# A change to a kernel

A Trainium2 kernel in raw Bass. Each change is traced through the code before it is run; then its result is given, and at the end why.

## The inputs

From the reference program:

~~~python
D_MODEL = 1024
BATCH = 1
SEQ = 1024
DEPTH = 1
DEC_BATCH = 8
DEC_SEQ = 16
PAST_LEN = 512
CHUNK = 64
SB_HEADS = 8
SB_HEAD_DIM = 64
SB_WIDTH = SB_HEADS * SB_HEAD_DIM
SB_Q_BLOCK = 128
HG_HEADS = 4
HG_KEY_DIM = 128
HG_VAL_DIM = 128
HG_KEY_WIDTH = HG_HEADS * HG_KEY_DIM
HG_VAL_WIDTH = HG_HEADS * HG_VAL_DIM
HG_BLOCK = 16
NORM_EPS = 1e-6
IN_SIZES = (SB_WIDTH, SB_WIDTH, SB_WIDTH, SB_WIDTH,
            HG_KEY_WIDTH, HG_KEY_WIDTH, HG_VAL_WIDTH, HG_VAL_WIDTH,
            D_MODEL, D_MODEL)
IN_WIDTH = sum(IN_SIZES)
kernel_name = 'stickbreak_hgrn2_streaming_step'
_drawn_inputs = setup_inputs
def setup_inputs(seed: int = 0) -> dict:
    key = jax.random.key(seed)
    ks = jax.random.split(key, 16)
    f32 = jnp.float32
    nrm = lambda k, shape: jax.random.normal(k, shape, f32)
    return {
        'x_prompt': nrm(ks[0], (BATCH, SEQ, D_MODEL)),
        'x_sample': nrm(ks[1], (DEC_BATCH, DEC_SEQ, D_MODEL)),
        'cache_sb_k': nrm(ks[2], (DEPTH, DEC_BATCH, PAST_LEN, SB_HEADS, SB_HEAD_DIM)),
        'cache_sb_v': nrm(ks[3], (DEPTH, DEC_BATCH, PAST_LEN, SB_HEADS, SB_HEAD_DIM)),
        'state_hgrn': 0.5 * nrm(ks[4], (DEPTH, DEC_BATCH, HG_HEADS, HG_KEY_DIM, HG_VAL_DIM)),
        'g_pre': 1.0 + 0.02 * nrm(ks[5], (DEPTH, D_MODEL)),
        'w_in': nrm(ks[6], (DEPTH, D_MODEL, IN_WIDTH)) * D_MODEL ** -0.5,
        'b_gate': 0.02 * nrm(ks[7], (DEPTH, 2 * D_MODEL)),
        'hg_lb_raw': 0.1 * nrm(ks[8], (DEPTH + 1, HG_KEY_WIDTH)),
        'hg_norm_g': 1.0 + 0.02 * nrm(ks[9], (DEPTH, HG_HEADS, HG_VAL_DIM)),
        'w_branch_a': nrm(ks[10], (DEPTH, SB_WIDTH, D_MODEL)) * SB_WIDTH ** -0.5,
        'w_branch_b': nrm(ks[11], (DEPTH, HG_VAL_WIDTH, D_MODEL)) * HG_VAL_WIDTH ** -0.5,
        'w_out': nrm(ks[12], (DEPTH, D_MODEL, D_MODEL)) * D_MODEL ** -0.5,
        'g_post': 1.0 + 0.02 * nrm(ks[13], (DEPTH, D_MODEL)),
    }
def setup_inputs(seed=0):
    import zlib
    import numpy as np
    out = dict(_drawn_inputs(seed))
    spreads = {}
    factors = {}
    for name, (base, spread) in spreads.items():
        noise = np.random.default_rng([zlib.crc32(name.encode()), seed]).standard_normal(out[name].shape)
        drawn = base * np.exp(spread * noise) if base else spread * noise
        out[name] = jnp.asarray(drawn.astype(out[name].dtype))
    for name, factor in factors.items():
        out[name] = (out[name] * factor).astype(out[name].dtype)
    return out
~~~

## The kernel

This version passes the check below. Parts that the changes do not touch are left out, as marked.

~~~python
from contextlib import ExitStack
import numpy as np
import concourse.bass as bass
from concourse import mybir
F32 = mybir.dt.float32
F32R = mybir.dt.float32r
ALU = mybir.AluOpType
ACT = mybir.ActivationFunctionType
P = 128
D = 1024
SEQ, STREAMS, DSEQ, PAST = 1024, 8, 16, 512
TOK = SEQ + STREAMS * DSEQ
WIN = 384
NW = TOK // WIN
KT_N = D // P
# ... lines 16 to 18 left out
NS = 24
PIECES = 3
EPS = 1e-6
BIG = 3.0e38
BLK = 32
NBLK = SEQ // BLK
NT = TOK // P
GATE_G0 = 4 * 2 * PAIRS
OUT_G0 = GATE_G0 + 3 * 8
# ... lines 28 to 46 left out
DIAGS = diagonals_until(NS - 1)
def sums_until(n):
    return sum(STEPS[i][1] > 0 for i in range(n + 1))
SUMS = sums_until(NS - 1)
def spread(weights, total):
    out, acc, done = [], 0.0, 0
    for w in weights:
        acc += w
        upto = int(round(total * acc / sum(weights)))
        out.append(list(range(done, upto)))
        done = upto
    return out
# ... lines 59 to 65 stand in the diff
for _dm in range(3, 8):
    MERGE += [("gate", _dm, 0), ("gate", _dm, 1), ("branch", _dm, 0)]
def gate_window_no(dm, kind, w):
    return 3 * GATE_G0 + 6 * dm + 3 * kind + w
def win_of(g):
    if g < GATE_G0:
        return 3 * g
    if g >= OUT_G0:
        return OUT_W0 + 3 * (g - OUT_G0)
    what, dm, kind = MERGE[g - GATE_G0]
    assert what == "gate"
    return gate_window_no(dm, kind, 0)
GATE_B_SLOT = (8, 7, 6, 8, 7, 8, 7, 8)
def slot_user_before(dm, kind):
# ... lines 80 to 85 stand in the diff
    return divmod(n, 3) if n < 18 else (6 + n % 2, (n - 18) // 2)
def tile_rank(n):
    wd, j, _ = STEPS[n]
    return 4 * wd + 3 - j
# ... lines 90 to 93 left out
SPLITS, SUM_SPLITS = rows_until(NS - 1), sum_rows_until(NS - 1)
SW = PAST + P
# ... lines 96 to 100 left out
def build(nc, xT, wch, ckT, cv, st, c1, c2, yT, okT, ov, osp, oss, spill):
    with ExitStack() as ctx:
# ... lines 103 to 124 left out
        xh, _ = take("xh", [P, KT_N, TOK], F32R)
# ... lines 126 to 137 left out
        stage, slots = [], {}
# ... lines 139 to 144 left out
        qT, kT, zA, v_nat, hq, kb, lf, i_nat, zB = stage
# ... lines 146 to 160 left out
        bm, _ = take("bm", [P, NBLK + STREAMS])
        be, _ = take("be", [P, NBLK + STREAMS])
        gg, _ = take("gg", [P, NBLK + STREAMS])
        em, _ = take("em", [P, STREAMS])
# ... lines 165 to 175 left out
        Es = place("Es", [P, 2, SW])
        CUs = place("CUs", [P, 2, SW])
        As = place("As", [P, 5, 256])
        EK = place("EK", [P, TOK])
        EQ = place("EQ", [P, TOK])
# ... lines 181 to 214 left out
        bank = [ctx.enter_context(nc.psum_tensor(f"bank{i}", [P, 512], F32)) for i in range(8)]
        CH, Z, OB, TB, XB = bank[0:2], bank[2:5], bank[5], bank[6], bank[7]
# ... lines 217 to 221 left out
        ident = cst(C1, k1, "ident")
        bgate, lbraw, hgn, gpre, gpost, eps_col = (cst(C1, k1, n) for n in ("bgate", "lbraw", "hgn", "gpre", "gpost", "eps"))
        negtri, negones, causal, hgmask, hgmask_s, smask, reset, reset_s, rows4, rows8 = (
# ... lines 225 to 248 left out
        s_lf = sem("forget_log")
# ... lines 250 to 283 left out
        s_cs = sem("sample_log_weights")
        s_as = sem("sample_weights")
        s_asm = sem("sample_weights_masked")
        s_ast = sem("sample_weights_turned")
        s_ate = sem("sample_weights_turned_in_sbuf")
# ... lines 289 to 292 left out
        s_scan = sem("decay_scanned")
        s_bmc = sem("block_ends_copied")
        s_A = sem("decay_centred")
        s_ge = sem("block_decay_log")
        s_EX = sem("decay_exp")
# ... lines 298 to 332 left out
        s_mg = sem("merged")
        s_mh = sem("merged_high")
        s_ml = sem("merged_low")
# ... lines 336 to 347 left out
        def need(eng, s, v):
            if v > 0:
                eng.wait_ge(s, v)
# ... lines 351 to 372 left out
        def _(sp):
# ... lines 374 to 395 left out
            for p in range(PAIRS):
# ... lines 397 to 401 left out
                else:
                    sp.wait_ge(s_xlo, NW * 4)
                    sp.wait_ge(s_xsa, NW * 3)
# ... lines 405 to 407 left out
                sp.wait_ge(s_qk, NS * (p + 1))
# ... lines 409 to 411 left out
                sp.dma_start(spill[p, :, 0:SEQ], zA[:, 0:SEQ]).then_inc(s_spA, 16)
# ... lines 413 to 416 left out
                sp.dma_start(spill[p, :, SEQ:TOK], zAs[:, :]).then_inc(s_spA, 16)
# ... lines 418 to 426 left out
                sp.wait_ge(s_ch, NBLK * (p + 1))
                sp.dma_start(osp[p], St[NBLK % 8][:, :]).then_inc(s_so, 16)
# ... lines 429 to 437 left out
            sp.wait_ge(s_spA, 32 * PAIRS)
            sp.wait_ge(s_spB, 16 * PAIRS)
            for t in range(3, 8):
# ... lines 441 to 447 stand in the diff
                    if lo < 6:
                        sp.wait_ge(s_yo, 2 * w + lo // 3 + 1)
                    else:
                        sp.wait_ge(s_yo3, w + 1)
                    r = slice(lo, hi)
                    sp.dma_start(yT[:, r, w * WIN:(w + 1) * WIN], yb[:, r, w * WIN:(w + 1) * WIN]).then_inc(s_out, 16)
            sp.wait_ge(s_out, 16 * 3 * NW)
# ... lines 455 to 459 left out
        def _(pe):
            def product(g, w, q, n=None):
                n = win_of(g) + w if n is None else n
# ... lines 463 to 467 left out
                for m in range(8 * q, 8 * q + 8):
                    k, part = m // 3, m % 3
                    if g == 0 and part == 0:
# ... lines 471 to 479 stand in the diff
                                         start=(m == 0), stop=(m == 23))
                    if m == 23:
                        i.then_inc(s_win, 1)
            def transpose_window(n, idx, src):
                pe.wait_ge(s_ev, n + 1)
                need(pe, s_te, idx)
                for t in range(3):
                    i = nc.tensor.transpose(TB[:, t * P:(t + 1) * P], src[:, t * P:(t + 1) * P], ident)
# ... lines 488 to 515 left out
            for p in range(PAIRS):
# ... lines 517 to 520 left out
                for n in range(B_STEPS):
# ... lines 522 to 536 left out
                    if 2 <= n <= NS + 1:
# ... lines 538 to 540 left out
                        def add(weights, rows, lo):
# ... lines 542 to 588 left out
                for m in range(A_STEPS):
                    if m == 0:
# ... lines 591 to 593 left out
                        for g in range(2):
                            own = qbd[:, 4 * g:4 * g + 4, :, :].rearrange("p i h t -> p (i h t)")
                            i = nc.tensor.matmul(Z[2][:, P * g:P * g + P], own, kTs[:, :], start=True, stop=True)
                        i.then_inc(s_zs, 1)
                        for g in range(2):
                            for r in range(4):
                                q = qbd[:, 4 * g + r, :, :].rearrange("p h t -> p (h t)")
                                i = nc.tensor.matmul(Z[g][32 * r:32 * r + 32, :], q, KT_[:, 4 * g + r, :], start=True, stop=True)
                            i.then_inc(s_zs, 1)
                    if m == 1:
                        for g in range(2):
                            pe.wait_ge(s_asm, 2 * p + g + 1)
                            for j in range(4):
                                nc.tensor.transpose(Z[g][:, P * j:P * j + P], Es[:, g, P * j:P * j + P], ident)
                            nc.tensor.transpose(Z[2][:, P * g:P * g + P], Es[:, g, PAST:SW], ident).then_inc(s_ast, 1)
                    if m == 2:
                        pe.wait_ge(s_gA, 2 * (p + 1))
                        pe.wait_ge(s_ate, p + 1)
                        for g in range(2):
                            nc.tensor.matmul(OB[:, P * g:P * g + P], As[:, 4, P * g:P * g + P], vs[:, :], start=(g == 0), stop=True,
                                             skip_group_check=True)
                        pe.wait_ge(s_kv[1], 16 * (p + 1))
                        for j in (3, 2, 1, 0):
                            for n in range(STREAMS):
                                g, r = divmod(n, 4)
                                i = nc.tensor.matmul(OB[32 * r:32 * r + 32, P * g:P * g + P], As[:, j, 32 * n:32 * n + 32],
                                                     V_[:, n, j, :], start=False, stop=True, skip_group_check=True)
                        i.then_inc(s_os, 1)
                    if m == 3:
                        pe.wait_ge(s_oso, p + 1)
                        for g in range(2):
                            i = nc.tensor.transpose(OB[:, 2 * P + P * g:2 * P + P * g + P], Os[:, P * g:P * g + P], ident)
                        i.then_inc(s_ost, 1)
                    if m >= 3:
                        c = m - 3
                        pieces, mid = A_PIECES[m], len(A_PIECES[m]) // 2
# ... lines 630 to 633 left out
                        if c < NT:
# ... lines 635 to 639 left out
                            nc.tensor.transpose(XB[:, 0:P], lf[:, c * P:(c + 1) * P], ident).then_inc(s_kt, 1)
# ... lines 641 to 647 left out
                        if 1 <= c <= NT:
# ... lines 649 to 653 left out
                            if b < 8:
                                if b >= 2:
                                    pe.wait_ge(s_ch, NBLK * p + 4 * (b - 1))
                                updates = ((Z[b % 2], b % 2),)
                            else:
                                pe.wait_ge(s_ch, NBLK * (p + 1))
# ... lines 660 to 669 left out
                        if 2 <= c <= NT + 1:
# ... lines 671 to 680 left out
                            if b < 8:
                                for s in range(4):
                                    nb = 4 * b + s
                                    if nb:
                                        pe.wait_ge(s_ch, NBLK * p + nb)
# ... lines 686 to 714 left out
            for g in range(GATE_G0 + 4, OUT_G0):
# ... lines 716 to 725 left out
                for w in range(NW):
# ... lines 727 to 729 left out
                    for half, bk in ((0, UA[n % 2]), (1, UB[n % 2])):
                        for m in range(12):
                            t, part = 4 * half + m // 3, m % 3
# ... lines 733 to 761 left out
        def _(act):
# ... lines 763 to 783 left out
            def window_attention(pp, w12):
                c, w = prologue_window(w12) if pp == 0 else divmod(w12, 3)
                n = win_of(8 * pp if pp else 0) + w12
                cols = slice(w * WIN, (w + 1) * WIN)
# ... lines 788 to 813 left out
            def window_recurrence(p, w12):
                c, w = divmod(w12, 3)
                n = win_of(4 + 8 * p) + w12
                cols = slice(w * WIN, (w + 1) * WIN)
# ... lines 818 to 838 left out
            def window_gate(dm, kind, w):
# ... lines 840 to 849 left out
                nc.scalar.activation(s, s, ACT.Exp, scale=-1.0).then_inc(s_sig, 1)
            def gate_slot_free(dm, kind):
                if dm < 2:
                    act.wait_ge(s_qk, NS * PAIRS)
                    act.wait_ge(s_av, NS * PAIRS)
# ... lines 855 to 862 left out
            def gated_high(t):
                act.wait_ge(s_gr[t], 16)
                nc.scalar.activation(gh[:, ROW_OF[t], :], graw[:, ROW_OF[t], :], ACT.Copy).then_inc(s_gh, 1)
# ... lines 866 to 878 left out
            nc.scalar.activation(lbv[:, 1:3, :], lbv[:, 1:3, :], ACT.Exp).then_inc(s_lbe, 1)
            act.wait_ge(s_lb, 6)
            nc.scalar.activation(lbv[:, 4, :], lbv[:, 4, :], ACT.Ln).then_inc(s_lbe, 1)
            for w in range(NW):
                act.wait_ge(s_xms, w + 1)
                need(act, s_xn, KT_N * w)
                nc.scalar.activation(xrs[:, :], Z[w][:, 0:WIN], ACT.Ln, scale=-1.0 / D, bias=eps_col).then_inc(s_xln, 1)
                act.wait_ge(s_xln, w + 1)
                nc.scalar.activation(xrs[:, :], xrs[:, :], ACT.Exp, scale=-0.5).then_inc(s_xrs, 1)
# ... lines 888 to 890 left out
                for r in range(4):
                    act.wait_ge(s_xn, KT_N * w + 2 * r + 2)
                    nc.scalar.activation(xh[:, 2 * r:2 * r + 2, w * WIN:(w + 1) * WIN], xw[w][:, 2 * r:2 * r + 2, :],
                                         ACT.Copy).then_inc(s_xhi, 1)
# ... lines 895 to 907 left out
            for p in range(PAIRS):
                recurrence_over(act, p - 1, norm=False)
                late = []
                for n in range(B_STEPS):
                    if n < NS:
# ... lines 913 to 916 left out
                        nc.scalar.activation(E[n % 3][:, c0:QW], Z[n % 3][:, c0:QW], ACT.Exp).then_inc(s_E, 1)
                        act.wait_ge(s_E, t + 1)
                        nc.scalar.activation(E[n % 3][:, c0:QW], E[n % 3][:, c0:QW], ACT.Ln, bias=1.0).then_inc(s_L, 1)
                    if 2 <= n <= NS + 1:
# ... lines 921 to 926 left out
                        nc.scalar.activation(Aw[m % 2][:, c0:QW], Z[m % 3][:, c0:QW], ACT.Exp).then_inc(s_a, 1)
# ... lines 928 to 935 left out
                for m in range(A_STEPS):
                    if m == 0:
                        parts = [(Es[:, :, PAST:SW], Z[2][:, 0:256].rearrange("r (g c) -> r g c", g=2))]
                        parts += [(Es[:, g, 0:PAST], Z[g][:, :]) for g in range(2)]
                        for r, (e, z) in enumerate(parts):
                            act.wait_ge(s_zs, 3 * p + r + 1)
# ... lines 942 to 947 stand in the diff
                            nc.scalar.activation(Es[:, g, :], CUs[:, g, :], ACT.Exp).then_inc(s_as, 1)
                        for g in range(2):
# ... lines 950 to 961 stand in the diff
                            act.wait_ge(s_kt, NT * p + c + 1)
                            need(act, s_KV, NT * p + c - 1 if c >= 2 else 0)
                            nc.scalar.activation(kendH[c % 2][:, :], XB[:, 0:P], ACT.Copy).then_inc(s_kn, 1)
                        for g in range(3):
                            if c == MS_STEP[g]:
# ... lines 967 to 969 left out
                                nc.scalar.activation(HRS[g][:, 0:n], XB[:, 0:n], ACT.Ln, scale=-1.0 / P, bias=eps_col).then_inc(s_hl, 1)
                                act.wait_ge(s_hl, 3 * p + g + 1)
                                nc.scalar.activation(HRS[g][:, 0:n], HRS[g][:, 0:n], ACT.Exp, scale=-0.5).then_inc(s_hr, 1)
                        if c in OUT_STEP:
                            g = OUT_STEP.index(c)
# ... lines 975 to 977 left out
                            nc.scalar.activation(OC[g][:, 0:n], OB[:, 0:n], ACT.Copy).then_inc(s_oc, 1)
# ... lines 979 to 988 left out
                    if p == PAIRS - 1 and m in RELOAD_STEPS:
                        gated_high(RELOAD_STEPS.index(m))
            for kind in range(2):
                for w in range(NW):
# ... lines 993 to 999 left out
                        gated_high(t)
            for dm in range(3, 8):
                for kind in range(2):
# ... lines 1003 to 1015 stand in the diff
                act.wait_ge(s_yl, w + 1)
                nc.scalar.activation(yrs[w][:, :], yrs[w][:, :], ACT.Exp, scale=-0.5).then_inc(s_yr, 1)
            act.wait_ge(s_u, 24)
            for n in range(3 * KT_N):
# ... lines 1020 to 1024 left out
                nc.scalar.activation(yb[:, k, w * WIN:(w + 1) * WIN], CH[n % 2][:, 0:WIN], ACT.Copy,
                                     scale=gpost[:, k:k + 1]).then_inc(s_ev, 1)
# ... lines 1027 to 1030 left out
        def _(dve):
            V = nc.vector
            def split_weights(g):
# ... lines 1034 to 1037 left out
                V.tensor_tensor(wl[g % 3][:, :, :], wr[g % 3][:, :, :], wh[g % 2][:, :, :].bitcast(F32),
                                ALU.subtract).then_inc(s_wlo, 1)
# ... lines 1040 to 1048 left out
            def low_parts(pp, what):
                dve.wait_ge(s_qkh, 6 * pp + (2, 6)[what])
                if what == 0:
                    for h in range(2):
                        own, other = slice(DH * h, DH * h + DH), slice(DH * (1 - h), DH * (1 - h) + DH)
                        V.tensor_tensor(KS[h][other, :], kT[own, 0:SEQ], KS[h][own, :].bitcast(F32), ALU.subtract).then_inc(s_qkl, 1)
# ... lines 1055 to 1057 left out
                for n, (h, dst) in enumerate(((1, 1), (1, 0), (0, 1), (0, 0))):
                    own, to = slice(DH * h, DH * h + DH), slice(DH * dst, DH * dst + DH)
                    if n >= 2:
                        dve.wait_ge(s_qkl, 6 * pp + 2 + n)
                    V.tensor_tensor(QL[h][to, :], qT[own, 0:SEQ], QS[h][own, :].bitcast(F32), ALU.subtract).then_inc(s_qkl, 1)
            def turn_attention(pp, w12):
                c, w = divmod(w12, 3)
                if c == 2:
                    turned(6 * pp + w, v_nat[:, w * WIN:(w + 1) * WIN], ((s_av, NS * pp), (s_vout, 16 * pp), (s_cp, 5 * pp)))
            def window_recurrence(p, w12):
                c, w = divmod(w12, 3)
                if w == 0:
                    split_weights(4 + 8 * p + c + 1)
            def turn_recurrence(p, w12):
# ... lines 1072 to 1077 stand in the diff
                for b in range(blocks):
                    i = V.scalar_tensor_tensor(imaskL[:, b0 + b, :], i_nat[:, c * P:(c + 1) * P], rows[:, b:b + 1],
                                               imaskH[:, b0 + b, :].bitcast(F32), ALU.mult, ALU.subtract)
                i.then_inc(s_iml, 1)
            def gated_low(t):
                dve.wait_ge(s_gh, t + 1)
                r = graw[:, ROW_OF[t], :]
                V.tensor_tensor(gl[:, ROW_OF[t], :], r, gh[:, ROW_OF[t], :].bitcast(F32), ALU.subtract).then_inc(s_gl, 1)
            for r in range(1, 4):
                dve.wait_ge(s_xsq, r + 1)
                need(dve, s_xsa, r - 1)
                V.tensor_tensor(xsa[0][:, :, :], xsa[0][:, :, :], xsq[r % 2][:, :, :], ALU.add).then_inc(s_xsa, 1)
            dve.wait_ge(s_c, 32)
            V.memset(qbd[:, :, :, :], 0.0).then_inc(s_qz, 1)
            V.tensor_scalar(ngate[:, :], bgate, -1.0, None, ALU.mult)
            V.tensor_tensor(lbv[:, 0, :], lbraw[:, 0:4], lbraw[:, 4:8], ALU.max).then_inc(s_lb, 1)
            dve.wait_ge(s_lb, 1)
            for r in range(2):
                V.tensor_tensor(lbv[:, 1 + r, :], lbraw[:, 4 * r:4 * r + 4], lbv[:, 0, :], ALU.subtract).then_inc(s_lb, 1)
            dve.wait_ge(s_lbe, 1)
            V.tensor_tensor(lbv[:, 3, :], lbv[:, 1, :], lbv[:, 2, :], ALU.add).then_inc(s_lb, 1)
# ... lines 1099 to 1101 left out
            V.tensor_tensor(lbv[:, 4, :], lbv[:, 2, :], lbv[:, 3, :], ALU.mult).then_inc(s_lb, 1)
# ... lines 1103 to 1106 left out
            V.tensor_copy(smask, OB[:, 0:256]).then_inc(s_cr, 1)
            for w in range(NW):
                def low(r):
                    dve.wait_ge(s_xhi, 4 * w + r + 1)
                    t, cols = slice(2 * r, 2 * r + 2), slice(w * WIN, (w + 1) * WIN)
                    V.tensor_tensor(xl[:, t, cols], xw[w][:, t, :], xh[:, t, cols].bitcast(F32), ALU.subtract).then_inc(s_xlo, 1)
                dve.wait_ge(s_xrs, w + 1)
                for k in range(KT_N):
                    V.scalar_tensor_tensor(xw[w][:, k, :], xw[w][:, k, :], gpre[:, k:k + 1], xrs[:, 0:WIN],
                                           ALU.mult, ALU.mult).then_inc(s_xn, 1)
# ... lines 1117 to 1129 left out
            for p in range(PAIRS):
                recurrence_over(dve, p - 1, norm=False)
                late = []
                for n in range(B_STEPS):
                    if n < NS:
# ... lines 1135 to 1138 left out
                        if diagonal(n):
                            i.then_inc(s_sp1, 1)
                            dve.wait_ge(s_sp1, DIAGS * p + diagonals_until(n))
                            V.tensor_tensor(e[:, c0:c0 + P], e[:, c0:c0 + P], causal, ALU.mult).then_inc(s_sp, 1)
                        else:
                            i.then_inc(s_sp, 1)
                        if q > 0:
# ... lines 1146 to 1149 left out
                            V.tensor_tensor(SPL[n % 2][:, c0:QW], e[:, c0:QW], SPH[n % 2][:, c0:QW].bitcast(F32),
                                            ALU.subtract).then_inc(s_spl, 1)
                        if q > 1:
# ... lines 1153 to 1156 left out
                            V.tensor_tensor(SUL[h][:, cs:QW], SUM[h][:, cs:QW], SUH[h][:, cs:QW].bitcast(F32),
                                            ALU.subtract).then_inc(s_Sl, 1)
                    if n >= 3:
                        wd, j, h = STEPS[n - 3]
                        if j == 0 and h == 1:
                            dve.wait_ge(s_silu, 6 * p + 3)
                            dve.wait_ge(s_av, NS * p + n - 2)
                            for g in range(2):
                                r = slice(DH * g, DH * g + DH)
                                i = V.tensor_tensor(zA[r, wd * QW:(wd + 1) * QW], OH[g][r, :], zA[r, wd * QW:(wd + 1) * QW],
                                                    ALU.mult)
                            i.then_inc(s_gA, 1)
                    if n == 12:
# ... lines 1170 to 1175 left out
                        dve.wait_ge(s_qz, 1)
                        for h in range(2):
                            r = slice(DH * h, DH * h + DH)
                            V.tensor_copy(qbd[r, :, h, :], qT[r, SEQ:TOK].rearrange("d (i t) -> d i t", t=DSEQ)).then_inc(s_cp, 1)
# ... lines 1180 to 1185 stand in the diff
                    for w12 in late:
                        window_recurrence(p, w12)
                for w12 in late:
                    turn_recurrence(p, w12)
                attention_over(dve, p)
# ... lines 1191 to 1201 stand in the diff
                        V.scalar_tensor_tensor(own, own, 88.0, Z[2][:, 0:256].rearrange("r (g c) -> r g c", g=2),
                                               ALU.min, ALU.max).then_inc(s_sps, 1)
                        dve.wait_ge(s_sps, 3 * p + 1)
                        V.tensor_tensor(own, own, smask.rearrange("r (g c) -> r g c", g=2), ALU.mult).then_inc(s_spm, 1)
                        for g in range(2):
                            e = Es[:, g, 0:PAST]
                            dve.wait_ge(s_Ls, 3 * p + g + 2)
                            V.scalar_tensor_tensor(e, e, 88.0, Z[g][:, :], ALU.min, ALU.max).then_inc(s_sps, 1)
                            dve.wait_ge(s_sps, 3 * p + g + 2)
# ... lines 1211 to 1241 stand in the diff
                        V.tensor_tensor(lf[:, 0:SEQ].rearrange("c (n t) -> c n t", t=BLK), kb[:, 0:SEQ].rearrange("c (n t) -> c n t", t=BLK),
                                        gg[:, 0:NBLK, None].broadcast_to([P, NBLK, BLK]), ALU.mult).then_inc(s_hke, 1)
                        V.tensor_tensor(lf[:, SEQ:TOK].rearrange("c (n t) -> c n t", t=DSEQ), kb[:, SEQ:TOK].rearrange("c (n t) -> c n t", t=DSEQ),
                                        gg[:, NBLK:, None].broadcast_to([P, STREAMS, DSEQ]), ALU.mult).then_inc(s_hke, 1)
                    if m == 2:
# ... lines 1247 to 1249 left out
                        V.tensor_tensor(S0s[:, :, :], S0s[:, :, :], em[:, :, None].broadcast_to([P, STREAMS, P]), ALU.mult).then_inc(s_S0m, 1)
                    if m == 3:
                        dve.wait_ge(s_ost, p + 1)
                        dve.wait_ge(s_cp, 5 * (p + 1))
                        ob = OB[:, 256:512].rearrange("d (i h t) -> d i h t", h=2, t=DSEQ)
                        for h in range(2):
                            r = slice(DH * h, DH * h + DH)
                            z = zAs[r, :].rearrange("d (i t) -> d i t", t=DSEQ)
                            V.tensor_tensor(z, ob[r, :, h, :], z, ALU.mult).then_inc(s_gs, 1)
                    if m >= 3:
                        c = m - 3
                        if c < NT:
# ... lines 1262 to 1264 left out
                            V.scalar_tensor_tensor(attm[c % 3][:, :], Z[2][:, 0:P], BIG, hgmask if c < 8 else hgmask_s,
                                                   ALU.min, ALU.mult).then_inc(s_atm, 1)
# ... lines 1267 to 1269 left out
                            V.tensor_tensor(kendL[c % 2][:, :], XB[:, 0:P], kendH[c % 2][:, :].bitcast(F32),
                                            ALU.subtract).then_inc(s_knl, 1)
                            if c < 8:
                                values_low(p, c)
                        if 1 <= c <= 8:
# ... lines 1275 to 1278 left out
                            for s in range(4):
# ... lines 1280 to 1283 left out
                                V.scalar_tensor_tensor(St[(n + 1) % 8][:, :], St[n % 8][:, :], gg[:, n:n + 1],
                                                       Z[b % 2][:, s * P:(s + 1) * P], ALU.mult, ALU.add).then_inc(s_ch, 1)
                        if c == NT + 1:
                            dve.wait_ge(s_h3, NT * (p + 1))
                            V.tensor_tensor(S0s[:, :, :], S0s[:, :, :], gg[:, NBLK:, None].broadcast_to([P, STREAMS, P]),
                                            ALU.mult).then_inc(s_ss1, 1)
                            dve.wait_ge(s_ss1, p + 1)
                            dve.wait_ge(s_KV, NT * (p + 1))
                            for half in range(2):
                                s = S0s[:, 4 * half:4 * half + 4, :].rearrange("c i v -> c (i v)")
                                V.tensor_tensor(s, Z[half][:, :], s, ALU.add).then_inc(s_ss, 1)
                        if c == 8:
                            values_low(p, c)
                        if c in MS_STEP:
# ... lines 1298 to 1301 left out
                            V.tensor_tensor(OC[g][:, 0:n], OC[g][:, 0:n], HRS[g][:, 0:n], ALU.mult).then_inc(s_hg1, 1)
                            dve.wait_ge(s_hg1, 3 * p + g + 1)
                            dve.wait_ge(s_silu, 6 * p + 6)
                            V.scalar_tensor_tensor(zB[:, t0 * P:t1 * P], OC[g][:, 0:n], hgn[:, p:p + 1], zB[:, t0 * P:t1 * P],
                                                   ALU.mult, ALU.mult).then_inc(s_hg, 1)
                    if p + 1 < PAIRS and m in STACK_STEPS[1:]:
                        low_parts(p + 1, STACK_STEPS.index(m) - 1)
                    if p + 1 < PAIRS:
                        for w12 in late:
                            turn_attention(p + 1, w12)
                        late = ended(A_PIECES[m])
                        for w12 in late:
                            window_attention(p + 1, w12)
                    else:
                        for w12 in ended(A_PIECES[m]):
                            if w12 % 3 == 0:
                                split_weights(32 + w12 // 3 + 1)
                        if m in RELOAD_STEPS:
                            gated_low(RELOAD_STEPS.index(m))
# ... lines 1321 to 1323 left out
            def products(dm, w):
                n = 3 * dm + w
                cols = slice(w * WIN, (w + 1) * WIN)
                dve.wait_ge(s_u, n + 1)
                dve.wait_ge(s_sig, 6 * dm + 3 + w + 1)
# ... lines 1329 to 1354 stand in the diff
                split_weights(OUT_G0 + k + 1)
            for w in range(NW):
                y, x = yb[:, 0:6, w * WIN:(w + 1) * WIN], xres[:, 0:6, w * WIN:(w + 1) * WIN]
                dve.wait_ge(s_yr, w + 1)
                dve.wait_ge(s_ev, OUT_W0 + 20 + 2 * w)
                for lo, hi in ((0, 3), (3, 6)):
                    V.tensor_tensor(y[:, lo:hi, :], y[:, lo:hi, :], yrs[w][:, None, :].broadcast_to([P, hi - lo, WIN]),
                                    ALU.mult).then_inc(s_yg, 1)
# ... lines 1363 to 1365 left out
                    V.tensor_tensor(y[:, lo:hi, :], y[:, lo:hi, :], x[:, lo:hi, :], ALU.add).then_inc(s_yo, 1)
        @block.gpsimd
        def _(pool):
            G = nc.gpsimd
            def silu_product(n, idx, half, z):
                pool.wait_ge(s_sg, half + 1)
                pool.wait_ge(s_ev, n + 1)
                G.tensor_tensor(z, z, tmpT[idx % 2][:, :], ALU.mult).then_inc(s_silu, 1)
# ... lines 1374 to 1381 left out
            for m in range(3, 3 * NW):
# ... lines 1383 to 1385 left out
                G.tensor_tensor(xsa[w % 2][:, :, :], xsa[w % 2][:, :, :], xsq[(3 * w + r) % 2][:, :, :], ALU.add).then_inc(s_xsa, 1)
            for w12 in range(12):
                window_attention(0, w12)
            for p in range(PAIRS):
                def later_sum(n):
# ... lines 1391 to 1406 left out
                    G.tensor_tensor(dst[:, lo:QW], dst[:, lo:QW], src[:, lo:QW], ALU.add).then_inc(s_S, 1)
                recurrence_over(pool, p - 1, norm=False)
                for n in range(B_STEPS):
                    if 2 <= n <= NS + 1 and diagonal(n - 2):
                        m = n - 2
                        c0 = first_col(m)
                        pool.wait_ge(s_a, NS * p + m + 1)
                        G.tensor_tensor(Aw[m % 2][:, c0:c0 + P], Aw[m % 2][:, c0:c0 + P], causal, ALU.mult).then_inc(s_am, 1)
# ... lines 1415 to 1421 left out
                for m in range(A_STEPS):
                    if m == 1:
                        pool.wait_ge(s_EX, 4 * (p + 1))
                        G.tensor_tensor(hq[:, :], hq[:, :], EQ[:, :], ALU.mult).then_inc(s_hqd, 1)
                    if 2 <= m < NT + 2:
# ... lines 1427 to 1434 left out
                        G.tensor_tensor(imaskH[:, b0:b0 + blocks, :],
                                        i_nat[:, None, c * P:(c + 1) * P].broadcast_to([P, blocks, P]),
                                        rows[:, :, None].broadcast_to([P, blocks, P]), ALU.mult).then_inc(s_im, 1)
# ... lines 1438 to 1440 left out
            for dm in range(8):
                for w in range(NW):
                    cols = slice(w * WIN, (w + 1) * WIN)
                    pool.wait_ge(s_mb, 3 * dm + w + 1)
                    pool.wait_ge(s_ma, 3 * dm + w + 1)
                    G.tensor_tensor(slots[dm][:, cols], slots[dm][:, cols], slots[GATE_B_SLOT[dm]][:, cols], ALU.add).then_inc(s_mg, 1)
            def add_square(k, w):
                pool.wait_ge(s_yq, (3 * k + w if k < 6 else 18 + 2 * w) + 1)
                need(pool, s_ya, 3 * (k - 2) + w + 1)
                G.tensor_tensor(ysa[w][:, :], ysa[w][:, :], ysq[w][:, :], ALU.add).then_inc(s_ya, 1)
            def finish(w):
# ... lines 1452 to 1454 left out
                G.tensor_tensor(y, y, yrs[w][:, None, :].broadcast_to([P, 2, WIN]), ALU.mult).then_inc(s_yg3, 1)
# ... lines 1456 to 1485 left out
def chunk_weights(w_in, wa, wb, w_out):
    def cols(m, c):
# ... lines 1488 to 1504 left out
    out.extend(cols(branches, dm) for dm in range(3))
    for dm in range(3, 8):
        gates(dm)
        out.append(cols(branches, dm))
    out.extend(cols(w_out, n) for n in range(8))
# ... lines 1510 to 1550 left out
~~~

## The check

Each version is built for the chip and then run in the instruction-level simulator with its race detector on. The run must end, and the outputs must be finite and agree with the reference within bounds. A version can fail by a data race, a semaphore race, a deadlock, NaN or inf, wrong values, a read of memory that it has not written, or a refusal by the build. The simulator fills memory that was never written with NaN and refuses most reads of bytes that still belong to an earlier tile. The race detector takes semaphore waits and drains, with what follows from them, as order. Queue order serves between TensorE's matmuls and transposes, except in the row-tile case below; on another engine it does not order a compute instruction's write after an earlier compute instruction's read, whatever the distance. It also counts as data races, when nothing orders them, two engines on one PSUM bank and 32-partition quadrant, reads included; two matmuls from different row tiles of one tiling mode into one bank and quadrant; and two Pool instructions in which different Q7 cores both read or both write the same 16 partitions, the cores being counted from each operand's start partition. A wait on an engine's compute instruction covers its earlier compute instructions. Most reads of SBUF or PSUM bytes last written under another tensor's name are refused, padding included.

## Change 1, to the kernel above

~~~diff
--- before.py
+++ after.py
@@ -59,7 +59,7 @@
 B_STEPS = NS + 3
 B_PIECES = spread([700 if n < 2 else max(QW - first_col(n), 300) if n < NS else 400 for n in range(B_STEPS)], 12 * PIECES)
 A_STEPS = 3 + NT + 3
-A_PIECES = spread([5, 4, 4] + [2] * (A_STEPS - 3), 12 * PIECES)
+A_PIECES = spread([7, 3, 3] + [2] * (A_STEPS - 3), 12 * PIECES)
 def ended(pieces):
     return [x // PIECES for x in pieces if x % PIECES == PIECES - 1]
 MERGE = [("gate", dm, kind) for dm in range(3) for kind in range(2)] + [("branch", dm, 0) for dm in range(3)]
@@ -80,6 +80,8 @@
     slot = dm if kind == 0 else GATE_B_SLOT[dm]
     return max([d for d in range(dm) if GATE_B_SLOT[d] == slot], default=-1)
 ROW_OF = (4, 5, 6, 3, 0, 1, 2, 7)
+MERGED = [(dm, 0) for dm in range(7)] + [(dm, 1) for dm in range(7)] + [(7, 0)]
+MERGED += [(dm, 2) for dm in range(7)] + [(7, 1), (7, 2)]
 def prologue_window(i):
     return (i % 2, i // 2) if i < 6 else (i // 3, i % 3)
 def output_product(n):
@@ -441,7 +443,7 @@
                 sp.dma_start(graw[:, ROW_OF[t], :], spill[t]).then_inc(s_gr[t], 16)
             for g in range(39, 64):
                 load_chunk(g)
-            sp.wait_ge(s_ml, 10)
+            sp.wait_ge(s_ml, len(MERGED))
             sp.dma_start(xres[:, :, :], xT).then_inc(s_xr, 16)
             for w in range(NW):
                 for lo, hi in ((0, 3), (3, 6), (6, 8)):
@@ -471,9 +473,9 @@
                         pe.wait_ge(s_xhi, 4 * w + k // 2 + 1)
                     if g == 0 and part == 1:
                         pe.wait_ge(s_xlo, 4 * w + k // 2 + 1)
-                    if g == OUT_G0 and part == 0 and (w == 0 or k == 7):
-                        pe.wait_ge(s_mh, k + 1 + w)
-                        pe.wait_ge(s_ml, k + 1 + w)
+                    if g == OUT_G0 and part == 0:
+                        pe.wait_ge(s_mh, MERGED.index((k, w)) + 1)
+                        pe.wait_ge(s_ml, MERGED.index((k, w)) + 1)
                     weights = wl[g % 3] if part == 2 else wh[g % 2]
                     rows = xl if part == 1 else xh
                     i = nc.tensor.matmul(CH[n % 2][:, 0:WIN], weights[:, k, :], rows[:, k, w * WIN:(w + 1) * WIN],
@@ -942,6 +944,12 @@
                             nc.scalar.activation(e, z, ACT.Exp).then_inc(s_Es, 1)
                             act.wait_ge(s_Es, 3 * p + r + 1)
                             nc.scalar.activation(e, e, ACT.Ln, bias=1.0).then_inc(s_Ls, 1)
+                        act.wait_ge(s_ge, 2 * (p + 1))
+                        nc.scalar.activation(gg[:, :], be[:, :], ACT.Exp).then_inc(s_EX, 1)
+                        nc.scalar.activation(em[:, :], bm[:, NBLK:], ACT.Exp).then_inc(s_EX, 1)
+                        act.wait_ge(s_A, 2 * (p + 1))
+                        nc.scalar.activation(EK[:, :], lf[:, :], ACT.Exp, scale=-1.0).then_inc(s_EX, 1)
+                        nc.scalar.activation(EQ[:, :], lf[:, :], ACT.Exp).then_inc(s_EX, 1)
                     if m == 1:
                         for g in range(2):
                             act.wait_ge(s_cs, 2 * p + g + 1)
@@ -950,12 +958,6 @@
                             act.wait_ge(s_ast, 2 * p + g + 1)
                             nc.scalar.activation(As[:, 0:4, P * g:P * g + P], Z[g][:, :].rearrange("s (j c) -> s j c", j=4), ACT.Copy)
                         nc.scalar.activation(As[:, 4, :], Z[2][:, 0:256], ACT.Copy).then_inc(s_ate, 1)
-                        act.wait_ge(s_ge, 2 * (p + 1))
-                        nc.scalar.activation(gg[:, :], be[:, :], ACT.Exp).then_inc(s_EX, 1)
-                        nc.scalar.activation(em[:, :], bm[:, NBLK:], ACT.Exp).then_inc(s_EX, 1)
-                        act.wait_ge(s_A, 2 * (p + 1))
-                        nc.scalar.activation(EK[:, :], lf[:, :], ACT.Exp, scale=-1.0).then_inc(s_EX, 1)
-                        nc.scalar.activation(EQ[:, :], lf[:, :], ACT.Exp).then_inc(s_EX, 1)
                     if m >= 3:
                         c = m - 3
                         if c < NT:
@@ -1003,13 +1005,10 @@
                     for w in range(NW):
                         window_gate(dm, kind, w)
             act.wait_ge(s_win, OUT_W0)
-            for dm in range(7):
-                act.wait_ge(s_mg, 3 * dm + 3)
-                nc.scalar.activation(xh[:, dm, :], slots[dm][:, :], ACT.Copy).then_inc(s_mh, 1)
-            for w in range(NW):
+            for dm, w in MERGED:
                 cols = slice(w * WIN, (w + 1) * WIN)
-                act.wait_ge(s_mg, 21 + w + 1)
-                nc.scalar.activation(xh[:, 7, cols], slots[7][:, cols], ACT.Copy).then_inc(s_mh, 1)
+                act.wait_ge(s_mg, 3 * dm + w + 1)
+                nc.scalar.activation(xh[:, dm, cols], slots[dm][:, cols], ACT.Copy).then_inc(s_mh, 1)
             def y_rstd(w):
                 act.wait_ge(s_yn, w + 1)
                 nc.scalar.activation(yrs[w][:, :], Z[w][:, 0:WIN], ACT.Ln, scale=-1.0 / D, bias=eps_col).then_inc(s_yl, 1)
@@ -1072,6 +1071,10 @@
                 c, w = divmod(w12, 3)
                 if c == 2:
                     turned(6 * p + 3 + w, i_nat[:, w * WIN:(w + 1) * WIN], ((s_h3, NT * p), (s_im, NT * p)))
+            def own_weights(p, g):
+                dve.wait_ge(s_as, 2 * p + g + 1)
+                V.scalar_tensor_tensor(Es[:, g, PAST:SW], Es[:, g, PAST:SW], BIG, smask[:, P * g:P * g + P],
+                                       ALU.min, ALU.mult).then_inc(s_asm, 1)
             def values_low(p, c):
                 dve.wait_ge(s_im, NT * p + c + 1)
                 blocks, rows, b0 = (4, rows4, 4 * (c % 2)) if c < 8 else (8, rows8, 0)
@@ -1180,6 +1183,27 @@
                         V.tensor_copy(kTs[:, :], kT[:, SEQ:TOK]).then_inc(s_cp, 1)
                         V.tensor_copy(vs[:, :], v_nat[:, SEQ:TOK]).then_inc(s_cp, 1)
                         V.tensor_copy(zAs[:, :], zA[:, SEQ:TOK]).then_inc(s_cp, 1)
+                    if NS - 9 <= n < NS:
+                        c = n - (NS - 9)
+                        cols = slice(c * P, (c + 1) * P)
+                        dve.wait_ge(s_lf, 3 * (p + 1))
+                        V.tensor_tensor_scan(lf[:, cols], reset if c < 8 else reset_s, lf[:, cols], 0.0,
+                                             ALU.mult, ALU.add).then_inc(s_scan, 1)
+                    if n == NS:
+                        need(dve, s_EX, 4 * p)
+                        dve.wait_ge(s_scan, NT * (p + 1))
+                        bp = lf[:, 0:SEQ].rearrange("c (n t) -> c n t", t=BLK)
+                        bs = lf[:, SEQ:TOK].rearrange("c (n t) -> c n t", t=DSEQ)
+                        V.tensor_copy(bm[:, 0:NBLK], bp[:, :, BLK // 2 - 1]).then_inc(s_bmc, 1)
+                        V.tensor_copy(bm[:, NBLK:], bs[:, :, DSEQ // 2 - 1]).then_inc(s_bmc, 1)
+                        V.tensor_copy(be[:, 0:NBLK], bp[:, :, BLK - 1]).then_inc(s_bmc, 1)
+                        V.tensor_copy(be[:, NBLK:], bs[:, :, DSEQ - 1]).then_inc(s_bmc, 1)
+                        dve.wait_ge(s_bmc, 4 * (p + 1))
+                        V.tensor_tensor(bp, bp, bm[:, 0:NBLK, None].broadcast_to([P, NBLK, BLK]), ALU.subtract).then_inc(s_A, 1)
+                        V.tensor_tensor(bs, bs, bm[:, NBLK:, None].broadcast_to([P, STREAMS, DSEQ]), ALU.subtract).then_inc(s_A, 1)
+                        V.tensor_tensor(be[:, :], be[:, :], bm[:, :], ALU.subtract).then_inc(s_ge, 1)
+                        dve.wait_ge(s_ge, 2 * p + 1)
+                        V.tensor_tensor(be[:, 0:NBLK - 1], be[:, 0:NBLK - 1], bm[:, 1:NBLK], ALU.add).then_inc(s_ge, 1)
                     for w12 in late:
                         turn_recurrence(p, w12)
                     late = ended(B_PIECES[n])
@@ -1191,11 +1215,6 @@
                 late = []
                 for m in range(A_STEPS):
                     if m == 0:
-                        dve.wait_ge(s_lf, 3 * (p + 1))
-                        for c in range(NT):
-                            cols = slice(c * P, (c + 1) * P)
-                            V.tensor_tensor_scan(lf[:, cols], reset if c < 8 else reset_s, lf[:, cols], 0.0,
-                                                 ALU.mult, ALU.add).then_inc(s_scan, 1)
                         dve.wait_ge(s_Ls, 3 * p + 1)
                         dve.wait_ge(s_cr, 3)
                         own = Es[:, :, PAST:SW]
@@ -1211,31 +1230,17 @@
                             dve.wait_ge(s_spm, p + 1)
                             V.tensor_tensor_scan(CUs[:, g, ::-1], reset[:, 1:2].broadcast_to([P, SW]), Es[:, g, ::-1], 0.0,
                                                  ALU.mult, ALU.add).then_inc(s_scu, 1)
+                            if g == 1:
+                                own_weights(p, 0)
                             dve.wait_ge(s_scu, 2 * p + g + 1)
                             V.tensor_tensor(CUs[:, g, 0:PAST], Z[g][:, :], CUs[:, g, 0:PAST], ALU.subtract)
                             V.tensor_tensor(CUs[:, g, PAST:SW], Z[2][:, P * g:P * g + P], CUs[:, g, PAST:SW],
                                             ALU.subtract).then_inc(s_cs, 1)
-                        dve.wait_ge(s_scan, NT * (p + 1))
-                        bp = lf[:, 0:SEQ].rearrange("c (n t) -> c n t", t=BLK)
-                        bs = lf[:, SEQ:TOK].rearrange("c (n t) -> c n t", t=DSEQ)
-                        V.tensor_copy(bm[:, 0:NBLK], bp[:, :, BLK // 2 - 1]).then_inc(s_bmc, 1)
-                        V.tensor_copy(bm[:, NBLK:], bs[:, :, DSEQ // 2 - 1]).then_inc(s_bmc, 1)
-                        V.tensor_copy(be[:, 0:NBLK], bp[:, :, BLK - 1]).then_inc(s_bmc, 1)
-                        V.tensor_copy(be[:, NBLK:], bs[:, :, DSEQ - 1]).then_inc(s_bmc, 1)
-                        dve.wait_ge(s_bmc, 4 * (p + 1))
-                        V.tensor_tensor(bp, bp, bm[:, 0:NBLK, None].broadcast_to([P, NBLK, BLK]), ALU.subtract).then_inc(s_A, 1)
-                        V.tensor_tensor(bs, bs, bm[:, NBLK:, None].broadcast_to([P, STREAMS, DSEQ]), ALU.subtract).then_inc(s_A, 1)
-                        V.tensor_tensor(be[:, :], be[:, :], bm[:, :], ALU.subtract).then_inc(s_ge, 1)
-                        dve.wait_ge(s_ge, 2 * p + 1)
-                        V.tensor_tensor(be[:, 0:NBLK - 1], be[:, 0:NBLK - 1], bm[:, 1:NBLK], ALU.add).then_inc(s_ge, 1)
+                        own_weights(p, 1)
                         dve.wait_ge(s_zs, 3 * (p + 1))
                         need(dve, s_so, 16 * p)
                         V.memset(St[0][:, :], 0.0).then_inc(s_S0, 1)
                     if m == 1:
-                        for g in range(2):
-                            dve.wait_ge(s_as, 2 * p + g + 1)
-                            V.scalar_tensor_tensor(Es[:, g, PAST:SW], Es[:, g, PAST:SW], BIG, smask[:, P * g:P * g + P],
-                                                   ALU.min, ALU.mult).then_inc(s_asm, 1)
                         dve.wait_ge(s_EX, 4 * (p + 1))
                         V.tensor_tensor(kb[:, :], kb[:, :], EK[:, :], ALU.mult).then_inc(s_hki, 1)
                         dve.wait_ge(s_hki, p + 1)
@@ -1329,26 +1334,27 @@
                 a, b = slots[dm][:, cols], slots[GATE_B_SLOT[dm]][:, cols]
                 V.tensor_tensor(a, UA[n % 2][:, 0:WIN], a, ALU.mult).then_inc(s_ma, 1)
                 V.tensor_tensor(b, UB[n % 2][:, 0:WIN], b, ALU.mult).then_inc(s_mb, 1)
-            def merged_low(dm, cols=slice(0, TOK), n=None):
-                dve.wait_ge(s_mh, dm + 1 if n is None else n)
+            def merged_low(dm, w):
+                cols = slice(w * WIN, (w + 1) * WIN)
+                dve.wait_ge(s_mh, MERGED.index((dm, w)) + 1)
                 V.tensor_tensor(xl[:, dm, cols], slots[dm][:, cols], xh[:, dm, cols].bitcast(F32), ALU.subtract).then_inc(s_ml, 1)
             for g in range(GATE_G0 + 4, OUT_G0):
                 what, dm, kind = MERGE[g - GATE_G0]
                 for w in range(NW):
                     if what == "branch":
                         if dm == 7:
-                            for d in ((0, 1), (2,), (3, 4))[w]:
-                                merged_low(d)
+                            for d in range(7):
+                                merged_low(d, w)
                         products(dm, w)
+                        if dm == 7 and w == 1:
+                            merged_low(7, 0)
                     if w == 0:
                         split_weights(g + 1)
                     if dm == 2 and what == "gate":
                         for t in ((3, 4), (5,), (6,), (7,), (), ())[3 * kind + w]:
                             gated_low(t)
-            merged_low(5)
-            merged_low(6)
-            for w in range(NW):
-                merged_low(7, slice(w * WIN, (w + 1) * WIN), 8 + w)
+            merged_low(7, 1)
+            merged_low(7, 2)
             dve.wait_ge(s_u, 24)
             V.memset(no4[:, :], -1.0).then_inc(s_no, 1)
             for k in range(KT_N - 1):
~~~

### Trace

**Step 1. The hunks in order.**
- `A_PIECES`: weights `[7, 3, 3]` for `[5, 4, 4]`, which moves product pieces between steps m.
- `MERGED`: a new list of 24 (dm, w) pairs.
- SP: `s_ml` wait becomes 24 before `xres` is loaded.
- PE, `g == OUT_G0`: waits on `s_mh`, `s_ml` by index in `MERGED`.
- ACT: four exps (`gg`, `em`, `EK`, `EQ`, `s_EX`) go from m == 1 to m == 0.
- ACT: the merged copies into `xh` go per window.
- DVE: new `own_weights` (`s_as`, `Es`, `smask`, `s_asm`).
- DVE: `lf` scans go to B steps 15 to 23; `bm`/`be` work goes to n == 24.
- DVE: the old scans and old block work go; `own_weights(p, 0)` sits inside g == 1, `own_weights(p, 1)` after the loop.
- DVE: `merged_low` goes per window.

**Step 2. Pieces.** NT = 9, so A_STEPS = 15. Both weight lists sum to 13 + 24 = 37, over 36 pieces. New cumulative counts are round(36·7/37) = 7, then 10, then 13. Old ones are 5, 9, 13. Pieces 0 to 6 end windows 0 and 1 at m = 0; piece 8 ends window 2 at m = 1; piece 11 ends window 3 at m = 2. From m = 3 nothing changes. Does piece 6 need a bank still in use? Window 2 shares `CH[n % 2]` with window 0, which ACT evicts in m = 0, without needing PE's piece 6. All seven pieces lie in one chunk, whose split came from the last recurrence chunk. No cycle shows in the printed lines.

**Step 3. MERGED order.** The list is (0..6, 0), (0..6, 1), (7, 0), (0..6, 2), (7, 1), (7, 2): 7 + 7 + 1 + 7 + 2 = 24. DVE at dm == 7 issues (0..6, 0) at w = 0. At w = 1 it issues (0..6, 1), then `products(7, 1)`, then (7, 0). At w = 2 it issues (0..6, 2), and after the loops (7, 1) and (7, 2). That is the list order, so `s_ml` index + 1 names the right write. For (7, 0) ACT waits `s_mg` 22, which needs products n = 21, issued at w = 0, before `merged_low(7, 0)`. PE for (k = 7, w = 0) waits 15 on both. For (0, 2) it waits 16. The end value 24 agrees with SP's wait.

ACT's `act.wait_ge(s_win, OUT_W0)` stays ahead of every write to `xh`, so gate products have finished reading it. `xl` is written after `s_mh`, hence after that wait too.

**Step 4. Scans in B.** Steps 15 to 23 give c = 0 to 8, nine increments, as `NT * (p + 1)` expects. The wait `s_lf >= 3 * (p + 1)` precedes each. Could ACT be unable to deliver `lf` by then? The printed `turn_recurrence` makes chunk 2 `i_nat`, so `lf` should come from an earlier chunk, whose pieces end by about half of the 36. The exact step depends on `first_col`, whose lines are left out. No cycle is visible.

At n == 24, `need(dve, s_EX, 4 * p)` covers the previous pair's ACT reads of `be` and `bm`. `s_scan` orders the scans before the copies, `s_bmc` before the subtractions, `s_ge` before the final add. The add reads `be` and `bm` in place over the same elements.

**Step 5. ACT's exps at m == 0.** `s_ge` 2(p + 1) and `s_A` 2(p + 1) are both reached at n == 24, before DVE's m == 0 work. They cover `be` and `lf`. `EK` and `EQ` are `place`d, so they may lie over B-phase buffers. ACT has already passed `s_zs >= 3p + 3`, which PE signals after all B matmuls; other users depend on `attention_over`, left out. `gg`'s earlier DVE readers precede DVE's `s_ge` increments.

**Step 6. Does `own_weights(p, 0)` hang?** For p = 0, DVE waits `s_as >= 1` in g == 1. ACT at m == 1 needs `s_cs >= 1`, incremented in DVE's g == 0. Before that, ACT must finish the evictions of windows 0 and 1 in its m = 0. Their products need PE, which has not yet met `s_asm`, and none of DVE's m == 0 work. The eviction waits are in left-out lines; nothing printed makes them need DVE's later work. ACT's second exp needs `s_cs >= 2`, given before `own_weights(p, 1)`. No cycle.

The operands of `own_weights` are in SBUF: `Es[:, g, PAST:SW]` after ACT's exp, and `smask`. `s_as` orders the ACT write before it. `Es[:, 1]` is rewritten by ACT only after `s_cs` 2, hence after DVE's scan of it.

**Step 7. What does the earlier `s_asm` release?** DVE's new order for p = 0, g = 1 is: scan into `CUs[:, 1]`; `own_weights(p, 0)`, which brings `s_asm` to 1; wait `s_scu >= 2`; `V.tensor_tensor(CUs[:, g, 0:PAST], Z[g][:, :], ...)`, reading `Z[1]`; then `V.tensor_tensor(CUs[:, g, PAST:SW], Z[2][:, P * g:P * g + P], ...)`, reading `Z[2][:, 128:256]` and bringing `s_cs` to 2.

PE at m == 1, g = 0 passes `pe.wait_ge(s_asm, 2 * p + g + 1)`, value 1. It transposes four blocks into `Z[0]`, then runs `nc.tensor.transpose(Z[2][:, P * g:P * g + P], Es[:, g, PAST:SW], ident).then_inc(s_ast, 1)`, writing `Z[2][:, 0:128]`.

`Z[0]` first: DVE read it in g = 0, and `s_cs` 1, then `s_as` 1, then `s_asm` 1 order that read before PE. It is safe. `Z[1]` is written only after `s_asm` 2, which comes after DVE's g = 1 reads through `s_cs` 2 and `s_as` 2.

`Z[2]` differs. The columns are disjoint, but the bank and all four quadrants are the same. The Trainium skill's PSUM page says that TensorE writing and VectorE reading one bank and quadrant collide even at disjoint columns. Is there another order? PE's only wait before this transpose is `s_asm` 1, whose increment precedes DVE's `Z[2]` read in the queue. DVE's read stands behind `s_as` 1, in `own_weights(p, 0)`, and `s_scu` 2, its own scan. It does not wait on `s_ast`. PE's m = 0 products finish regardless of that read. So neither direction is ordered.

**Step 8. The old order as contrast.** Formerly both `s_asm` increments stood in DVE's m == 1, after both g iterations, so every `Z[2]` read preceded PE's first transpose. Moving the first into g == 1 removed exactly that edge. A middle pair repeats it: p = 1 has `s_asm` 3 released before the `s_cs` 4 read. The last pair does the same.

**Step 9. Forecast.** The merge order, scans and exps close as far as printed. What remains is the PE write to `Z[2][:, 0:128]` against the DVE read of `Z[2][:, 128:256]`, with no semaphore path either way, present from the first pair. The detector counts one bank and quadrant as a conflict without needing actual overlap in time. A hang through left-out eviction waits is only a possibility. A data race is forecast.

Verdict before the run: it fails with a data race (chance of passing: 4 in 100).

### Result

The version failed with a data race.

~~~text
PsumBankConflict: PSUM bank conflict (core 0): PE WRITE(bank4) and the earlier DVE READ(bank4) both use PSUM bank 4, partitions 0-31, and nothing orders them: the earlier instruction is DVE instruction #229 and engine PE is only synchronized with DVE instructions through #227.
Prior Instruction I-11062 : DVE TensorTensor out=[dt.float32@CUs_119_set+1152:[[1280, 128], [1, 128]]] in=[dt.float32@bank4_set+128:[[512, 128], [1, 128]], dt.float32@CUs_119_set+1152:[[1280, 128], [1, 128]]] op=AluOpType.subtract  update:S[sample_log_weights]++1
Current Instruction I-1554 :  PE Matmult out=[dt.float32@bank4_set:[[512, 128], [1, 128]]] in=[dt.float32@k1_59_set:[[173, 128], [1, 128]], dt.float32@Es_118_set+512:[[1280, 128], [1, 128]]] start_tensor_calc=True stop_tensor_calc=True is_transpose=True tile_size=(128, 128) tile_position=(0, 0)  update:S[sample_weights_turned]++1
~~~

## Trying a fix

Step 7 found it: bank4 is `Z[2]`. PE's I-1554 writes columns 0 to 127; DVE's #229 (I-11062) reads from column 128, while `s_asm` synchronizes PE only through #227. PE can wait for #229's own `s_cs` increment; this keeps the early `own_weights(p, 0)`.

~~~diff
--- before.py
+++ after.py
@@ -608,4 +608,5 @@
                             for j in range(4):
                                 nc.tensor.transpose(Z[g][:, P * j:P * j + P], Es[:, g, P * j:P * j + P], ident)
+                            pe.wait_ge(s_cs, 2 * (p + 1))
                             nc.tensor.transpose(Z[2][:, P * g:P * g + P], Es[:, g, PAST:SW], ident).then_inc(s_ast, 1)
                     if m == 2:
~~~

The wait for `s_cs` at 2(p + 1) puts the `Z[2]` transpose after both DVE reads of that bank, while the four `Z[0]` transposes keep their earlier release. The increment needs `s_as` 2p + 1, which needs only `s_cs` 2p + 1 and ACT's earlier work, never `s_ast`, so no cycle appears. The main risk is a hidden fault in the left-out lines, such as what the earlier `EK` and `EQ` writes overlie. Chance of passing: 77 in 100.

The patched version passed the check.

The pass confirms that `s_cs` at 2(p + 1) cures the fault and that the added wait closes no cycle in the simulator; the patched version was not run on a chip. "both DVE reads of that bank" is miscounted: the `ALU.max` line also reads `Z[2]`, and the wait covers it too. Given up: the first `s_ast` follows the g = 1 subtraction, but ACT's second exp already waits for that count. For g = 1 the wait is redundant.

## Why change 1 failed

The rule comes from the check and the PSUM page of the Trainium skill: two engines on one bank and quadrant with nothing to order them conflict, even at disjoint columns. Before the change both `s_asm` increments stood in DVE's m == 1, after every `Z[2]` read of m == 0.

No bytes overlap, but by the PSUM page an overlap in time on a chip raises `PSUM_COLLISION` and can corrupt DVE's read. How often they would meet was not run.

The trace in hindsight. The forecast was right. Step 7 decided it, and step 8 named the lost edge. The piece counts, the 24 merge entries and waits 15, 16 and 22 recount correctly. One slip: step 4, "reads `be` and `bm` in place over the same elements": only `be` is in place, while `bm[:, 1:NBLK]` is shifted by one. Steps 2, 4, 5 and 6 rested partly on left-out lines (evictions, chunk order of `lf`, `attention_over`). The patched version's pass settles the hang doubt and the moved scans and exps for the simulator.

To carry over. When a semaphore increment is moved earlier on an engine, list every PSUM access that used to precede it and no longer does, and check whether the waiter reads or writes any of those banks with nothing else to order the two, by bank and quadrant, not by column.
